# A change to a kernel

A Trainium2 kernel in raw Bass. Each change is traced through the code before it is run; then its result is given, and at the end why.

## The inputs

From the reference program:

~~~python
D_MODEL = 1024
BATCH = 1
SEQ = 512
DEPTH = 1
HEAD_DIM = 64
BRANCH_WIDTH = 8 * HEAD_DIM
RWKV_HEADS = BRANCH_WIDTH // HEAD_DIM
RWKV_WIDTH = BRANCH_WIDTH
RWKV_W_LORA = 64
RWKV_A_LORA = 64
RWKV_G_LORA = 128
RWKV_LN_EPS = 64e-5
NSA_HEADS = BRANCH_WIDTH // HEAD_DIM
NSA_KV_GROUPS = 2
NSA_WIDTH = BRANCH_WIDTH
NSA_KV_WIDTH = NSA_KV_GROUPS * HEAD_DIM
CMP_STRIDE = 16
CMP_LEN = 2 * CMP_STRIDE
CMP_HIDDEN = 256
SEL_BLOCK = 64
SEL_TOPK = 16
SEL_OVERLAP_W = (1.0, 2.0, 2.0, 2.0, 1.0)
SEL_FORCE_SCORE = 1e4
NSA_WINDOW = 512
Q_BLOCK = 128
SWA_HEADS = BRANCH_WIDTH // HEAD_DIM
SWA_KV_HEADS = 2
SWA_WIDTH = BRANCH_WIDTH
SWA_KV_WIDTH = SWA_KV_HEADS * HEAD_DIM
SWA_WINDOW = 128
REL_BUCKETS = 32
REL_MAX_DIST = 1024
FFN_HIDDEN = ((8 * D_MODEL + 3 * 256 - 1) // (3 * 256)) * 256
N_BRANCHES = 3
NORM_EPS = 1e-6
NEG_INF = -1e30
RWKV_COLS = 3 * RWKV_WIDTH + RWKV_W_LORA + RWKV_A_LORA + RWKV_G_LORA
NSA_COLS = NSA_WIDTH + 6 * NSA_KV_WIDTH + 3 * NSA_HEADS
~~~

The reference program's inputs, by name, type and shape:

~~~text
x: float32 [1, 512, 1024]
norm_pre_mix: float32 [1, 1024]
norm_post_mix: float32 [1, 1024]
norm_pre_ffn: float32 [1, 1024]
norm_post_ffn: float32 [1, 1024]
w_in: float32 [1, 1024, 6936]
rwkv_mu: float32 [1, 1792]
rwkv_w0: float32 [1, 512]
rwkv_w2: float32 [1, 64, 512]
rwkv_a0: float32 [1, 512]
rwkv_a2: float32 [1, 64, 512]
rwkv_g2: float32 [1, 128, 512]
rwkv_k_k: float32 [1, 512]
rwkv_k_a: float32 [1, 512]
rwkv_r_k: float32 [1, 8, 64]
rwkv_ln_w: float32 [1, 512]
rwkv_ln_b: float32 [1, 512]
nsa_pe_k: float32 [1, 32, 64]
nsa_pe_v: float32 [1, 32, 64]
nsa_ck_w1: float32 [1, 2048, 256]
nsa_ck_w2: float32 [1, 256, 64]
nsa_cv_w1: float32 [1, 2048, 256]
nsa_cv_w2: float32 [1, 256, 64]
swa_sinks: float32 [1, 8]
rel_bias: float32 [32, 16]
w_branch: float32 [1, 3, 512, 1024]
w_out: float32 [1, 1024, 1024]
ffn_w_gate: float32 [1, 1024, 2816]
ffn_w_up: float32 [1, 1024, 2816]
ffn_w_down: float32 [1, 2816, 1024]
~~~

## The kernel

This version passes the check below. Parts that the changes do not touch are left out, as marked.

~~~python
import numpy as np
import concourse.bass as bass
from concourse import mybir
F32 = mybir.dt.float32
F32R = mybir.dt.float32r
ALU = mybir.AluOpType
ACT = mybir.ActivationFunctionType
AX = mybir.AxisListType
T, D, P = 512, 1024, 128
HD, NH = 64, 8
BW = NH * HD
KC = D // P
# ... lines 13 to 17 left out
NCMP = T // 16 - 1
WIN = 128
C = 64
CH = 256
# ... lines 22 to 35 left out
for _name, _n in (("ident", 128), ("bones", 128), ("ones", 128), ("maskG", 128), ("maskA", C), ("m1", C),
                  ("m2", C), ("m4", C), ("m8", C), ("m16", C), ("m32", C), ("eye", C), ("reset", 512), ("sel", 32)):
# ... lines 38 to 41 left out
def constants():
    con = np.zeros((P, NCON + 4 * P), np.float32)
    s, t = np.arange(P)[:, None], np.arange(P)[None, :]
    put = lambda name, x: con.__setitem__((slice(None), slice(CON[name], CON[name] + x.shape[1])), x)
    put("ident", s == t)
    put("bones", (s // C) == (t // C))
    put("ones", np.ones((P, P)))
    put("maskG", np.where(t < C, (s % C) < (t % C), (s % C) <= (t % C)))
    r, u = s % C, np.arange(C)[None, :]
    put("maskA", r < u)
    put("eye", r == u)
    for m in (1, 2, 4, 8, 16, 32):
        put(f"m{m}", (r // (2 * m) == u // (2 * m)) & (r % (2 * m) < m) & (u % (2 * m) >= m))
    put("reset", np.broadcast_to(np.arange(T) % C != 0, (P, T)))
    head = np.arange(4)[:, None] * 2 + np.arange(P)[None, :] // HD
    put("sel", (head.T[:, :, None] == np.arange(NH)).reshape(P, 4 * NH))
    put("selT", np.pad((head.reshape(1, 4 * P) == np.arange(NH)[:, None]), ((0, P - NH), (0, 0))))
# ... lines 59 to 64 left out
        hot[32 if d < 0 or d >= WIN else int(np.searchsorted(BUCKET0, d, side="right")) - 1, 640 + x] = 1
    return con, hot
JOBS = []
for _n in range(14):
    JOBS.append(("rwkv", _n, 0, 8))
NS0 = len(JOBS)
for _n in range(11):
    JOBS.append(("nsa", _n, 0, 8))
SW0 = len(JOBS)
# ... lines 74 to 80 stand in the diff
for _n in range(8):
    JOBS.append(("cmp", _n // 4, _n % 4, 4))
CMP1 = len(JOBS)
NGG = 3
JOBS += _gates[NGA:3 * (KC - GS)]
GC0 = len(JOBS)
JOBS += _gates[3 * (KC - GS):]
MERGE0 = len(JOBS)
for _d in range(KC):
    for _b in range(3):
        JOBS.append(("branch", 3 * _d + _b, 0, 4))
OUT0 = len(JOBS)
for _n in range(KC):
    JOBS.append(("out", _n, 0, 8))
FF0 = len(JOBS)
for _f in range(NF):
    JOBS.append(("ffg", _f, 0, 8))
    JOBS.append(("ffu", _f, 0, 8))
DN0 = len(JOBS)
DPARTS = [6, 6, 5, 5]
for _d in range(KC):
    for _q in range(4):
        JOBS.append(("down", _d, _q, DPARTS[_q]))
# ... lines 104 to 117 left out
    return JOBS[n][0] == "cmp"
def group_of(n):
    return sum(not is_cmp(m) for m in range(n))
def width_of(n):
    return 8 if is_cmp(n) else JOBS[n][3]
def loaded_value(n):
    return 16 * sum(LOADS[m] for m in range(n % NRAW, n + 1, NRAW))
FILL = []
# ... lines 126 to 132 stand in the diff
STEPS = []
for _i in range(4):
    STEPS.append(("cmp", _i, 0, 0))
    STEPS += [("nsa", _i, _j, _b) for _j in range(4) for _b in range(2)]
NSA_STEPS = len(STEPS)
# ... lines 138 to 148 stand in the diff
_k = 0
for _f in FILL:
    _k += _f
    DONE.append(NS0 + int(np.sum(_ends <= _k)))
assert DONE[-1] == MERGE0
FILLED = np.cumsum(FILL)
ATT_JOB = NS0 + int(np.sum(_ends - 8 < FILLED[PT_ATT - 1] + 8))
assert all(j[3] == 8 for j in JOBS[ATT_JOB - 1:MERGE0])
# ... lines 157 to 163 left out
GROUP_END = [max(n for n in range(NST) if group_of_step(n) == o) for o in range(8)]
def build(nc, x, w_in, w_branch, w_out, w_gate, w_up, w_down, w2, a2, g2, ck1, ck2, cv1, cv2, sinks, rel_bias,
# ... lines 166 to 175 left out
    per = Region(base)
# ... lines 177 to 189 left out
    def at(name, kb, shape, dt=F32):
# ... lines 191 to 195 left out
    AR = at("AR", 52, [P, 4, 2, P])
    BK = at("BK", 56, [P, 4, 2, P])
    BKT = at("BKT", 60, [P, 2, 4, P])
    SV = at("SV", 64, [P, 2, BW])
    G = at("G", 68, [P, 2, NH, P])
    AL = at("AL", 76, [P, NH, C])
    AM = at("AM", 78, [P, 2, NH, C])
    XS = at("XS", 82, [P, NH, C])
    XC = at("XC", 84, [P, NH, C])
    UI = at("UI", 86, [P, NH, C])
    E1 = at("E1", 88, [P, 4, P])
    E2 = at("E2", 90, [P, 4, P])
    T1 = at("T1", 98, [P, 2, 4, C])
    ST = at("ST", 100, [P, 2, 4, C])
# ... lines 210 to 216 left out
    NQ = at("NQ", 110.5, [P, 10, T])
# ... lines 218 to 272 left out
    def mask(name, n=128):
        c = CON[name] - NCONP
        return MASK[:, c:c + n]
# ... lines 276 to 283 left out
    DB, R = psum[0:2], psum[2:8]
# ... lines 285 to 292 left out
    sem = lambda name: nc.alloc_semaphore(name)
    con_in, x_in, par_in, wsmall_in, hot_in = sem("con_in"), sem("x_in"), sem("par_in"), sem("wsmall_in"), sem("hot_in")
    tb_in, tbs_in, g2_in, cw2_in, rows_out = sem("tb_in"), sem("tbs_in"), sem("g2_in"), sem("cw2_in"), sem("rows_out")
    w_loaded = [sem(f"w_loaded{s}") for s in range(NRAW)]
    spill_out = [sem(f"spill_out{e}") for e in range(NSTAGE)]
    swq_in, gates_in = sem("swq_in"), [sem(f"gates_in{s}") for s in range(2)]
    w_hi, w_lo, dense_done, dense_evac = sem("w_hi"), sem("w_lo"), sem("dense_done"), sem("dense_evac")
    prow_T, prow_ok, rel_mm, rel_ok, rel_tbl = sem("prow_T"), sem("prow_ok"), sem("rel_mm"), sem("rel_ok"), sem("rel_tbl")
    rel_in, sc_used = sem("rel_in"), sem("sc_used")
    xT_done, xsq_ok, xlo_ok, xsum_ok = sem("xT_done"), sem("xsq_ok"), sem("xlo_ok"), sem("xsum_ok")
    norm_ss, norm_std, norm_rinv = sem("norm_ss"), sem("norm_std"), sem("norm_rinv")
    mixed_ok, tanh_ok, eps_ok = sem("mixed_ok"), sem("tanh_ok"), sem("eps_ok")
    zmm_done, sig_ok = sem("zmm_done"), sem("sig_ok")
    kk_raw, kk_sq, kk_ss, kk_std, kk_rinv, kk_bc, kk_ok = (sem(s) for s in (
        "kk_raw", "kk_sq", "kk_ss", "kk_std", "kk_rinv", "kk_bc", "kk_ok"))
    selt_in = sem("selt_in")
    cum_ok = sem("cum_ok")
    exp_ok, arbk_ok, ag_mm, bkend_ok, vt_T, vt_ok, bkt_T, bkt_ok = (sem(s) for s in (
# ... lines 311 to 318 stand in the diff
    xsplit_ok, cmp_read, hg_u, hg_t, hg_ok, kv_mm, kv_ok = (sem(s) for s in (
        "xsplit_ok", "cmp_read", "hg_u", "hg_t", "hg_ok", "kv_mm", "kv_ok"))
    qk_mm, sc_ok, p_exp, rd_ok, p_ok, snk_ok, p_T, pt_dve, pt_act, pv_mm, o_ev = (sem(s) for s in (
        "qk_mm", "sc_ok", "p_exp", "rd_ok", "p_ok", "snk_ok", "p_T", "pt_dve", "pt_act", "pv_mm", "o_ev"))
    zero_ok, hi_piece = sem("zero_ok"), sem("hi_piece")
    ohi_ok, olo_ok, gsig_ok, mt_ok, mhi_ok, mlo_ok = (sem(s) for s in (
        "ohi_ok", "olo_ok", "gsig_ok", "mt_ok", "mhi_ok", "mlo_ok"))
    xtok_in, gpm_in, out_t, o_sq, o_bias, o_std, ox_ok = (sem(s) for s in (
        "xtok_in", "gpm_in", "out_t", "o_sq", "o_bias", "o_std", "ox_ok"))
    x1_ok, x1T, x1_sq, x1_std, h2hi_ok, h2lo_ok, diag_ok = (sem(s) for s in (
        "x1_ok", "x1T", "x1_sq", "x1_std", "h2hi_ok", "h2lo_ok", "diag_ok"))
    ff_gate, ff_sig, ff_x, ff_hid, ff_hi, ff_lo = (sem(s) for s in (
        "ff_gate", "ff_sig", "ff_x", "ff_hid", "ff_hi", "ff_lo"))
    dn_sq, dn_sum, dn_gain, dn_T, tok_act, fin_ok, out_stored = (sem(s) for s in (
# ... lines 333 to 335 left out
    def job_sources(n):
        kind, i, part, _ = JOBS[n]
        every, full = slice(0, P), slice(0, {"cmp": CH, "out": T}.get(kind, P))
        if kind in ("nsa", "swa") and i < 4:
            c = (NSA0 if kind == "nsa" else SWA0) + HD * i
            return [(every, slice(0, HD), chunked(w_in, c, HD)), (every, slice(HD, P), chunked(w_in, c + 4 * HD, HD))]
        if kind == "rwkv":
            return [(every, full, chunked(w_in, P * i))]
        if kind == "nsa":
            return [(every, full, chunked(w_in, NSA0 + P * i))]
        if kind == "swa":
            return [(every, full, chunked(w_in, SWA0 + P * i))]
        if kind == "gate":
            return [(every, full, chunked(w_in, GATE0 + (i % 3) * D + P * (i // 3)))]
        if kind == "cmp":
            return [(every, full, chunked((ck1, cv1)[i][part * 4 * P:(part + 1) * 4 * P, :], 0, CH))]
        if kind == "branch" and i % 3 == 0:
            return [(every, full, chunked(w_branch[0], P * (i // 3)))]
        if kind == "branch":
            heads = w_branch[i % 3].rearrange("(g j d) n -> g d j n", g=2, d=HD)
            return [(slice(HD * g, HD * g + HD), full, heads[g][:, :, P * (i // 3):P * (i // 3) + P]) for g in range(2)]
        if kind == "out":
            return [(every, full, chunked(w_out, T * (i // 4), T)[:, 2 * (i % 4):2 * (i % 4) + 2, :])]
# ... lines 359 to 371 left out
    class Chain:
        def __init__(self, eng, name):
            self.eng, self.sem, self.n = eng, nc.alloc_semaphore(name), 0
        def do(self, ins):
            self.n += 1
            ins.then_inc(self.sem, 1)
        def link(self, ins):
            self.do(ins)
            self.eng.wait_ge(self.sem, self.n)
        def settle(self):
            self.eng.wait_ge(self.sem, self.n)
    block = nc.Block()
    with block:
        @block.sync
        def _(sp):
# ... lines 387 to 389 left out
            for n in range(FF0):
# ... lines 391 to 399 left out
                for d in range(GS, KC):
                    if n == MERGE0 + max(1, 3 * (d - 2)):
                        sp.wait_ge(pv_mm, NSA_STEPS)
# ... lines 403 to 439 left out
        def _(pool):
# ... lines 441 to 483 left out
            def weigh(n):
                kind, i, j, b = STEPS[n]
                pool.wait_ge(rd_ok, n + 1)
                if kind == "cmp":
                    nc_ = 8 * i + 7
                    e = ECB[:, :, :, :].rearrange("p g j c -> p (g j) c")[:, :, 0:nc_]
                    pool.tensor_tensor(e, e, CWT.unsqueeze(2).broadcast_to([P, NH, nc_]), ALU.mult).then_inc(p_ok, 1)
# ... lines 491 to 499 left out
            for n in range(NST + 3):
                if n < NST and STEPS[n][0] == "swa":
                    pool.wait_ge(p_T, n - 2)
                    pool.tensor_copy(EB[:, n % 3, :, keys_of(n):keys_of(n) + 1],
                                     NSNK[:, STEPS[n][2]:NH:4].unsqueeze(2)).then_inc(snk_ok, 1)
# ... lines 505 to 510 left out
            for u in range(4):
                if u == 2:
                    pool.wait_ge(xtok_in, 32)
                    for n in range(8):
                        t, cols = n // 2, slice(T * (n % 2), T * (n % 2) + T)
                        pool.wait_ge(ox_ok, n + 1)
                        pool.tensor_tensor(X1TOK[:, t, cols], OX[:, t % 2, cols], XTOK[:, t, cols], ALU.add).then_inc(x1_ok, 1)
# ... lines 518 to 528 left out
        def _(act):
# ... lines 530 to 534 left out
            def hi_part(n):
# ... lines 536 to 540 left out
                act.activation(split_of(n)[0][:, 0:width_of(n), :], WRAW[:, n % NRAW, 0:width_of(n), :],
                               ACT.Copy).then_inc(w_hi, 1)
            act.wait_ge(prow_ok, 2)
            for k in range(KC):
# ... lines 545 to 549 left out
                if k == 3:
# ... lines 551 to 554 left out
                    selt = con[0:NH, CON["selT"]:CON["selT"] + 4 * P].rearrange("h (m p) -> h m p", m=4)
                    act.dma_start(SELT[0][:, :, :], selt).then_inc(selt_in, 16)
                    act.dma_start(HOT[:, :], hot).then_inc(hot_in, 16)
                    act.dma_start(SNK, bass.AP(sinks.tensor, 0, [[0, P], [1, NH]])).then_inc(hot_in, 16)
# ... lines 559 to 562 left out
            for n in range(2, NS0):
# ... lines 564 to 571 left out
                if n == 12:
                    act.wait_ge(kk_ss, 1)
                    act.activation(SSUM[0:NH, :], R[5][0:NH, :], ACT.Sqrt).then_inc(kk_std, 1)
# ... lines 575 to 585 left out
            def chunk_exps(cp):
                at0 = slice(cp * P, (cp + 1) * P)
# ... lines 588 to 590 left out
            chunk_exps(0)
            for cp in range(4):
                act.wait_ge(vt_T, cp + 1)
                if cp:
                    act.wait_ge(ys_mm, 2 * cp)
                for c in range(2):
                    act.activation(SV[64:128, c, :], R[c][64:128, :], ACT.Copy).then_inc(vt_ok, 1)
                if cp < 3:
# ... lines 599 to 611 stand in the diff
                            act.activation(BKT[:, c, :, :], R[4 + c][:, :].rearrange("p (m n) -> p m n", m=4),
                                           ACT.Copy).then_inc(bkt_ok, 1)
                for c in range(2):
# ... lines 615 to 621 stand in the diff
                                   ACT.Copy).then_inc(y_ok, 1)
            act.wait_ge(ys_mm, 8)
            act.wait_ge(st_ok, 9)
            rows = bias_rows.tensor
            act.dma_start(TB[:, :, :], bass.AP(rows, 0, [[1, P], [1024, NH], [1, T]])).then_inc(tb_in, 16)
            hi_part(CMP0)
            hi_part(CMP0 + 1)
            for m in range(4):
# ... lines 630 to 641 left out
            act.activation(SSUM[0:NH, :], R[0][0:NH, :], ACT.Sqrt, scale=1.0 / HD, bias=EPSC[0:NH, 1:2]).then_inc(gn_std, 1)
# ... lines 643 to 653 left out
            act.dma_start(TBS[:, :, :], bass.AP(rows, 640, [[1, P], [1024, NH], [1, 256]])).then_inc(tbs_in, 16)
# ... lines 655 to 657 left out
            for b in range(2):
                act.activation(VT[:, b, :, :], R[2 + b][:, :].rearrange("p (a b) -> p a b", a=4),
                               ACT.Copy).then_inc(vtok_ok, 1)
            def exps(n):
# ... lines 662 to 668 left out
                if kind == "swa":
                    act.wait_ge(snk_ok, n - NSA_STEPS + 1)
# ... lines 671 to 676 left out
            def second_half(n):
# ... lines 678 to 680 left out
                act.activation(PTB[:, n % 2, 1, 0:keys_of(n)], R[3][:, 0:keys_of(n)], ACT.Copy).then_inc(pt_act, 1)
            def group_out(o):
                act.wait_ge(pv_mm, GROUP_END[o] + 1)
                act.activation(O[:, 1 + o // 4, :, P * (o % 4):P * (o % 4) + P],
                               R[4 + o % 2][:, :].rearrange("p (a b) -> p a b", a=4), ACT.Copy).then_inc(o_ev, 1)
# ... lines 686 to 693 left out
            for b in range(3):
                for m in range(4):
# ... lines 696 to 698 left out
                    act.activation(OHI[:, b, m, :], O[:, b, m, :], ACT.Copy).then_inc(ohi_ok, 1)
# ... lines 700 to 702 left out
            for d in range(KC):
# ... lines 704 to 711 left out
                act.activation(MHI[:, d, :], MT[:, d % 2, :], ACT.Copy).then_inc(mhi_ok, 1)
# ... lines 713 to 756 left out
            def hi_loop(n, i, chunks):
                act.wait_ge(w_loaded[n % NRAW], i * 16 + loaded_value(n))
                act.wait_ge(dense_done, i * 4 + (n - NSPL + 1))
                act.activation(WHI[:, n % NSPL, 0:chunks, :], WRAW[:, n % NRAW, 0:chunks, :],
                               ACT.Copy).then_inc(w_hi, 1)
            def ffn_act(f, i):
# ... lines 763 to 765 left out
                act.activation(DHI[:, bass.ds(i * 2 + f, 1), :],
                               FT[:, 3 * (f % 2) + 2, :], ACT.Copy).then_inc(ff_hi, 1)
# ... lines 768 to 792 left out
            def token_copy(at0, b, count):
                act.wait_ge(dn_T, count)
                act.activation(OTOK[:, :, at0], R[2 + b][:, :].rearrange("p (t n) -> p t n", t=4), ACT.Copy)                   .then_inc(tok_act, 1)
# ... lines 796 to 811 left out
        def _(dve):
# ... lines 813 to 818 left out
            def evac(n):
# ... lines 820 to 823 left out
                if kind in ("nsa", "swa") and i < 4:
                    dst = NQ[:, i, :] if kind == "nsa" else stage(n)
# ... lines 826 to 850 left out
            def evacs(point):
                while NS0 + state["evac"] < DONE[point]:
                    n = NS0 + state["evac"]
                    if n == CMP0:
                        chain.settle()
                    evac(n)
                    state["evac"] += 1
# ... lines 858 to 864 left out
            for k in range(KC):
# ... lines 866 to 870 left out
                else:
                    dve.wait_ge(xsum_ok, k)
                    dve.tensor_tensor(SSUM[:, :], SSUM[:, :], SQ[:, k % 2, :], ALU.add).then_inc(xsum_ok, 1)
# ... lines 874 to 877 left out
            for n in range(NS0):
# ... lines 879 to 884 left out
                dve.scalar_tensor_tensor(out=RW[:, n, :], in0=DSH[:, :], scalar=par("mu", n), in1=cur,
                                         op0=ALU.mult, op1=ALU.add).then_inc(mixed_ok, 1)
# ... lines 887 to 895 left out
                if n == 11:
                    dve.wait_ge(kk_std, 1)
                    link(dve.tensor_scalar(SSUM[0:NH, :], SSUM[0:NH, :], 1e-12, None, ALU.max))
                    dve.reciprocal(SSUM[0:NH, :], SSUM[0:NH, :]).then_inc(kk_rinv, 1)
# ... lines 900 to 905 left out
            for m in range(4):
                if m >= 2:
                    evacs(PT_UP + m)
                dve.wait_ge(sig_ok, 2 * m + 2)
                link(dve.tensor_scalar(CUM[:, m, :], CUM[:, m, :], -float(np.exp(-0.5)), None, ALU.mult))
                dve.tensor_tensor_scan(CUM[:, m, :], mask("reset", T), CUM[:, m, :], 0.0, ALU.mult, ALU.add)\
# ... lines 912 to 916 left out
                do(dve.scalar_tensor_tensor(out=RW[:, 4 + m, :], in0=DSH[:, :], scalar=1.0, in1=RW[:, 4 + m, :],
                                              op0=ALU.add, op1=ALU.mult))
                link(dve.scalar_tensor_tensor(out=AA[:, m, :], in0=KK[:, m, :], scalar=-1.0, in1=AA[:, m, :],
                                              op0=ALU.mult, op1=ALU.mult))
            evacs(PT_UP + 4)
            dve.memset(ST[:, :, :, :], 0.0).then_inc(st_ok, 1)
            def two(ap):
                return ap.rearrange("p m (c t) -> p m c t", c=2)
            def scaled_bk(cp):
                at0 = slice(cp * P, (cp + 1) * P)
                dve.wait_ge(exp_ok, 2 * cp + 2)
                if cp:
                    dve.wait_ge(bkt_T, cp)
                do(dve.tensor_tensor(BK[:, :, :, 0:C], two(AA[:, :, at0]), two(E2[:, :, :]), ALU.mult))
# ... lines 931 to 936 stand in the diff
                s = slice(cp * P, (cp + 1) * P)
                if cp:
                    dve.wait_ge(ys_mm, 2 * cp)
                do(dve.tensor_copy(PCS.rearrange("p (m c) -> p m c", c=2).unsqueeze(3), two(E1[:, :, :])[:, :, :, C - 1:C]))
                do(dve.tensor_tensor(AR[:, :, :, C:P], two(RW[:, 0:4, s]), two(E1[:, :, :]), ALU.mult))
                do(dve.tensor_tensor(AR[:, :, :, 1:C], two(KK[:, :, s])[:, :, :, 1:C], two(E1[:, :, :])[:, :, :, 0:C - 1],
                                     ALU.mult))
                dve.tensor_copy(AR[:, :, :, 0:1], two(KK[:, :, s])[:, :, :, 0:1]).then_inc(arbk_ok, 1)
# ... lines 945 to 951 stand in the diff
                            AL[64 * q:64 * q + 64, 4 * c:4 * c + 4, :],
                            R[2 + 2 * c + q][0:64, :].rearrange("p (a b) -> p a b", a=4)[:, :, 0:C],
                            mask("maskA", C)[0:64, :].unsqueeze(1).broadcast_to([64, 4, C]), ALU.mult))
                chain.settle()
                def am(lv):
                    dve.tensor_tensor(AM[:, lv % 2, :, :], AL[:, :, :], every(f"m{1 << lv}"), ALU.mult).then_inc(am_ok, 1)
                def masked(c, q):
                    dve.tensor_tensor(G[:, c, 4 * q:4 * q + 4, :], R[2 + 2 * c + q][:, :].rearrange("p (a b) -> p a b", a=4),
                                      mask("maskG").unsqueeze(1).broadcast_to([P, 4, P]), ALU.mult).then_inc(g_ok, 1)
                am(0)
                am(1)
                dve.wait_ge(am_ok, 6 * cp + 1)
# ... lines 964 to 1010 stand in the diff
            evacs(PT_GN)
            dve.wait_ge(y_ok, 8)
            for kv in range(2):
                dve.wait_ge(dense_evac, group_of(NS0 + 10) + 1)
                pe = PARC[:, PAR["pe"] + 32 * kv:PAR["pe"] + 32 * kv + 32]
                for l in range(2):
                    for g in range(2):
                        p = slice(64 * g, 64 * g + 64)
                        src = NQ[p, 4 + kv, :]
                        for half in range(2):
                            v = src[:, 16 * half:16 * half + 16 * NCMP].rearrange("p (c j l) -> p j c l", j=8, l=2)[:, :, :, l]
                            e = pe[p, :].rearrange("p (j l) -> p j l", l=2)[:, 8 * half:8 * half + 8, l:l + 1]
                            do(dve.tensor_tensor(XF[64 * l:64 * l + 64, 8 * half:8 * half + 8, g * NCMP:(g + 1) * NCMP],
                                                 v, e.broadcast_to([64, 8, NCMP]), ALU.add))
# ... lines 1025 to 1029 left out
            for m in range(4):
                dve.wait_ge(gn_mean, m + 1)
                dve.scalar_tensor_tensor(out=TMP[:, m, :], in0=R[m][:, :], scalar=-1.0 / HD, in1=KK[:, m, :],
                                         op0=ALU.mult, op1=ALU.add).then_inc(gn_c, 1)
# ... lines 1034 to 1037 left out
            evacs(PT_GN + 1)
            gn_bonus(1)
            evacs(PT_GN + 2)
            dve.wait_ge(gn_std, 1)
            dve.reciprocal(SSUM[0:NH, :], SSUM[0:NH, :]).then_inc(gn_rinv, 1)
# ... lines 1043 to 1048 left out
            evacs(PT_GN + 3)
            for m in range(4):
                dve.wait_ge(gn_aff, m + 1)
                dve.wait_ge(gn_b, m + 1)
                link(dve.tensor_tensor(AA[:, m, :], AA[:, m, :], TMP[:, m, :], ALU.add))
# ... lines 1054 to 1074 left out
            def scores(n):
# ... lines 1076 to 1079 left out
                if kind == "cmp":
# ... lines 1081 to 1096 left out
                    dve.tensor_tensor(e, e, CMAX.unsqueeze(2).broadcast_to([P, NH, nc_]), ALU.subtract).then_inc(sc_ok, 2)
                    return
                w, tiles = keys_of(n), TB if kind == "nsa" else TBS
                for g in range(2):
                    h = j + 4 * g
                    first = 3e38 if kind == "nsa" else NSNK[:, h:h + 1]
                    dve.tensor_tensor_reduce(EB[:, n % 3, g, 0:w], R[g][:, 0:w], bias_of(tiles, h, w - 1, w),
                                             -1.0, first, ALU.add, ALU.min, STAT[:, n % 4, g:g + 1]).then_inc(sc_ok, 1)
            def weights(n):
                kind, i, j, b = STEPS[n]
                dve.wait_ge(p_exp, n + 1)
                if kind == "cmp":
# ... lines 1109 to 1112 left out
                    dve.tensor_tensor(CWT, CWT, GLT[:, i, 0:NH], ALU.mult).then_inc(rd_ok, 1)
# ... lines 1114 to 1165 left out
            dve.tensor_scalar(OBIAS, OSS[:, 0:4], 1.0 / D, EPS, ALU.mult, ALU.add).then_inc(o_bias, 1)
# ... lines 1167 to 1215 left out
            with dve.Fori(0, KC // 2) as i:
                for b in range(2):
                    dve.wait_ge(dn_sq, i * 2 + (b + 1))
                    dve.tensor_tensor(SSUM[:, :], SSUM[:, :], SQ[:, 0, :], ALU.add).then_inc(dn_sum, 1)
                    dve.wait_ge(dn_T, i * 2 + (b + 1))
                    gain = PARC[:, bass.ds(i * 2 + (PAR["g_post_ffn"] + b), 1)]
                    dve.tensor_tensor(OF[:, b, :], DB[b][:, :], gain.broadcast_to([P, T]), ALU.mult).then_inc(dn_gain, 1)
# ... lines 1223 to 1225 left out
            for n in range(8):
# ... lines 1227 to 1229 left out
                dve.scalar_tensor_tensor(out=OTOK[:, t, cols], in0=OTOK[:, t, cols], scalar=RTOK[:, t:t + 1],
                                         in1=X1TOK[:, t, cols], op0=ALU.mult, op1=ALU.add).then_inc(fin_ok, 1)
        @block.tensor
        def _(pe):
            dense = {"n": 0, "k": 0}
            def rhs(n, k):
                kind, i, part, _ = JOBS[n]
                if kind == "cmp":
                    kv, c = i, 4 * part + k
                    return XHI[:, kv, c, :], XLO[:, kv, c, :]
                if kind == "branch":
                    return OHI[:, i % 3, k, :], OLO[:, i % 3, k, :]
                return HHI[:, k, :], HLO[:, k, :]
# ... lines 1243 to 1247 left out
            def cmp_product(n, k, hi, lo, start, stop):
                dst, cols = R[5][0:2 * NCMP, 0:CH], slice(2 * k, 2 * k + 2)
# ... lines 1250 to 1279 left out
            def fill(point):
                steps(FILL[point])
# ... lines 1282 to 1308 left out
            for m in range(4):
                pe.wait_ge(kk_sq, m + 1)
                last = pe.matmul(R[5][0:NH, :], mask("sel", 32)[:, NH * m:NH * m + NH], TMP[:, m, :], start=m == 0, stop=m == 3)
# ... lines 1312 to 1315 left out
            for m in range(4):
                last = pe.matmul(R[m][:, :], SELT[0][:, m, :], SSUM[0:NH, :], start=True, stop=True)
# ... lines 1318 to 1321 left out
            for m in range(4):
# ... lines 1323 to 1327 left out
                fill(PT_UP + m)
            pe.wait_ge(sig_ok, 8)
            fill(PT_UP + 4)
            def values_T(cp):
                flat = RW[:, :, :].rearrange("p a t -> p (a t)")
                for c in range(2):
                    for m in range(4):
                        at0 = (8 + m) * T + cp * P + c * C - C
                        last = tr(R[c][:, m * P:(m + 1) * P], flat[:, at0:at0 + P])
                last.then_inc(vt_T, 1)
            pe.wait_ge(st_ok, 1)
            values_T(0)
            half = [slice(0, 64), slice(64, 128)]
            for cp in range(4):
                pt = PT_CP[cp]
                fill(pt)
                pe.wait_ge(arbk_ok, cp + 1)
                if cp:
                    pe.wait_ge(y_ok, 2 * cp)
                    pe.wait_ge(st_ok, 2 * cp + 1)
                for c in range(2):
                    for h in range(NH):
                        q, m = h % 2, h // 2
                        last = pe.matmul(R[2 + 2 * c + q][:, m * P:(m + 1) * P], BK[half[q], m, c, :], AR[half[q], m, c, :],
# ... lines 1352 to 1420 stand in the diff
                        for q in range(2):
                            h = 2 * m + q
                            last = pe.matmul(R[2][half[q], m * C:(m + 1) * C], BKT[:, c, m, half[q]],
                                             SV[:, c, h * HD:(h + 1) * HD], start=True, stop=True)
                    last.then_inc(s_mm, 1)
                    for m in range(4):
                        for q in range(2):
                            h = 2 * m + q
                            last = pe.matmul(R[4 + c][half[q], m * C:(m + 1) * C], SV[:, c, h * HD:(h + 1) * HD],
                                             G[:, c, 4 * q + m, C:P], start=False, stop=True, skip_group_check=True)
# ... lines 1431 to 1437 stand in the diff
            for m in range(4):
                pe.matmul(R[m][:, :], bones, KK[:, m, :], start=True, stop=True).then_inc(gn_mean, 1)
            def gn_bonus(m):
                pe.wait_ge(gn_bp, m + 1)
                if m:
                    pe.wait_ge(gn_b, m)
                pe.matmul(R[4][:, :], bones, CUM[:, m, :], start=True, stop=True).then_inc(gn_bmm, 1)
            gn_bonus(0)
            fill(PT_GN + 1)
            gn_bonus(1)
            fill(PT_GN + 2)
            for m in range(4):
                pe.wait_ge(gn_sq, m + 1)
                last = pe.matmul(R[0][0:NH, :], mask("sel", 32)[:, NH * m:NH * m + NH], KK[:, m, :], start=m == 0, stop=m == 3)
            last.then_inc(gn_var, 1)
            gn_bonus(2)
            fill(PT_GN + 3)
# ... lines 1455 to 1457 left out
            for m in range(4):
                pe.matmul(R[m][:, :], SELT[1][:, m, :], SSUM[0:NH, :], start=True, stop=True).then_inc(gn_bc, 1)
# ... lines 1460 to 1463 left out
            fill(PT_GN + 4)
            fill(PT_GN + 5)
# ... lines 1466 to 1665 left out
    one = lambda name: a[name][0]
# ... lines 1667 to 1686 left out
~~~

## The check

Each version is built for the chip and then run in the instruction-level simulator with its race detector on. The run must end, and the outputs must be finite and agree with the reference within bounds. A version can fail by a data race, a semaphore race, a deadlock, NaN or inf, wrong values, a read of memory that it has not written, or a refusal by the build. The simulator fills memory that was never written with NaN and refuses most reads of bytes that still belong to an earlier tile. The race detector takes semaphore waits and drains, with what follows from them, as order. Queue order serves between TensorE's matmuls and transposes, except in the row-tile case below; on another engine it does not order a compute instruction's write after an earlier compute instruction's read, whatever the distance. It also counts as data races, when nothing orders them, two engines on one PSUM bank and 32-partition quadrant, reads included; two matmuls from different row tiles of one tiling mode into one bank and quadrant; and two Pool instructions in which different Q7 cores both read or both write the same 16 partitions, the cores being counted from each operand's start partition. A wait on an engine's compute instruction covers its earlier compute instructions. Most reads of SBUF or PSUM bytes last written under another tensor's name are refused, padding included.

## Change 1, to the kernel above

~~~diff
--- before.py
+++ after.py
@@ -74,7 +74,7 @@
 for _n in range(6):
     JOBS.append(("swa", _n, 0, 8))
 GS = 3
-NGA = 5
+NGA = 1
 _gates = [("gate", _i, 0, 8) for _i in list(range(3 * GS, 3 * KC)) + list(range(3 * GS))]
 JOBS += _gates[:NGA]
 CMP0 = len(JOBS)
@@ -126,7 +126,7 @@
 PT_UP = len(FILL); FILL += [3, 3, 3, 3, 8]
 PT_CP = []
 for _cp in range(4):
-    PT_CP.append(len(FILL)); FILL += [5 if _cp == 0 else 2, 6] + [1, 1] * 5 + [1, 1, 1, 1, 4]
+    PT_CP.append(len(FILL)); FILL += [5 if _cp == 0 else 2, 4, 4] + [0] * 4 + [1, 1, 1, 1, 1, 4]
 _left = 8 * (CMP0 - NS0) - sum(FILL)
 assert _left >= 0, _left
 PT_GN = len(FILL); FILL += [3, _left - 3, 16, 16, 8, 8 * (NGG - 1)]
@@ -138,11 +138,11 @@
 for _i in range(4):
     STEPS += [("swa", _i, _j, 2) for _j in range(4)]
 NST = len(STEPS)
-PT_ATT = len(FILL); FILL += [2] * (NSA_STEPS + 3)
+PT_ATT = len(FILL); FILL += [3] * (NSA_STEPS + 3)
 _ends = np.cumsum([j[3] for j in JOBS[NS0:MERGE0]])
 _rest = _ends[-1] - sum(FILL)
 _rest -= 8
-FILL += [2 * (_rest // (2 * (NST - NSA_STEPS)))] * (NST - NSA_STEPS)
+FILL += [_rest // (NST - NSA_STEPS)] * (NST - NSA_STEPS)
 FILL[-1] += _ends[-1] - 8 - sum(FILL)
 PT_SPLIT = len(FILL); FILL += [8]
 DONE = []
@@ -311,8 +311,8 @@
         "exp_ok", "arbk_ok", "ag_mm", "bkend_ok", "vt_T", "vt_ok", "bkt_T", "bkt_ok"))
     am_ok, x0_ok, xc0_ok, g_ok, u_mm, ui_ok, xc_mm, xs_mm, xc_ok, xs_ok = (sem(s) for s in (
         "am_ok", "x0_ok", "xc0_ok", "g_ok", "u_mm", "ui_ok", "xc_mm", "xs_mm", "xc_ok", "xs_ok"))
-    t1_mm, t1_ok, sa_mm, sa_dve, sa_act, s_mm, ys_mm, y_ok, st_ok = (sem(s) for s in (
-        "t1_mm", "t1_ok", "sa_mm", "sa_dve", "sa_act", "s_mm", "ys_mm", "y_ok", "st_ok"))
+    tv_mm, t1_mm, t1_ok, sa_mm, sa_dve, sa_act, s_mm, ys_mm, y_ok, st_ok = (sem(s) for s in (
+        "tv_mm", "t1_mm", "t1_ok", "sa_mm", "sa_dve", "sa_act", "s_mm", "ys_mm", "y_ok", "st_ok"))
     gn_mean, gn_c, gn_sq, gn_var, gn_std, gn_bp, gn_bmm, gn_b, gn_rinv, gn_bc, gn_n, gn_aff, gn_ok = (sem(s) for s in (
         "gn_mean", "gn_c", "gn_sq", "gn_var", "gn_std", "gn_bp", "gn_bmm", "gn_b", "gn_rinv", "gn_bc", "gn_n", "gn_aff", "gn_ok"))
     vtok_T, vtok_ok, gl_ok, gl_T, glt_ok = (sem(s) for s in ("vtok_T", "vtok_ok", "gl_ok", "gl_T", "glt_ok"))
@@ -599,13 +599,15 @@
                     act.wait_ge(arbk_ok, cp + 1)
                     chunk_exps(cp + 1)
                 for lv in range(1, 6):
-                    if lv < 5:
-                        act.wait_ge(xc_mm, 4 * cp + lv)
-                        act.activation(XC[:, :, :], R[1][:, :].rearrange("p (a b) -> p a b", a=NH),
-                                       ACT.Copy).then_inc(xc_ok, 1)
-                    act.wait_ge(xs_mm, 5 * cp + lv)
-                    act.activation(XS[:, :, :], R[2][:, :].rearrange("p (a b) -> p a b", a=NH),
-                                   ACT.Copy).then_inc(xs_ok, 1)
+                    for c in range(2):
+                        slots = slice(4 * c, 4 * c + 4)
+                        if lv < 5:
+                            act.wait_ge(xc_mm, 8 * cp + 2 * (lv - 1) + c + 1)
+                            act.activation(XC[:, slots, :], R[c][:, 256:512].rearrange("p (a b) -> p a b", a=4),
+                                           ACT.Copy).then_inc(xc_ok, 1)
+                        act.wait_ge(xs_mm, 10 * cp + 2 * (lv - 1) + c + 1)
+                        act.activation(XS[:, slots, :], R[2 + c][:, 0:256].rearrange("p (a b) -> p a b", a=4),
+                                       ACT.Copy).then_inc(xs_ok, 1)
                     if lv == 4:
                         act.wait_ge(bkt_T, cp + 1)
                         for c in range(2):
@@ -615,7 +617,7 @@
                     g = 2 * cp + c
                     act.wait_ge(sa_mm, g + 1)
                     act.activation(SV[0:64, c, :].rearrange("p (m q i) -> p m q i", q=2, i=HD)[:, :, 1, :],
-                                   R[1][0:64, 0:256].rearrange("p (m i) -> p m i", m=4), ACT.Copy).then_inc(sa_act, 1)
+                                   R[3][0:64, 0:256].rearrange("p (m i) -> p m i", m=4), ACT.Copy).then_inc(sa_act, 1)
                     act.wait_ge(ys_mm, g + 1)
                     t0 = cp * P + c * C
                     act.activation(KK[:, :, t0:t0 + C], R[4 + c][:, 0:256].rearrange("p (a b) -> p a b", a=4),
@@ -931,6 +933,7 @@
                 do(dve.tensor_tensor(BK[:, :, :, C:P], two(RW[:, 4:8, at0]), two(E2[:, :, :]), ALU.mult))
             blocks = lambda ap: ap.rearrange("p (a b) -> p a b", b=C)
             every = lambda name: mask(name, C).unsqueeze(1).broadcast_to([P, NH, C])
+            eyes = mask("eye", C).unsqueeze(1).broadcast_to([P, 4, C])
             scaled_bk(0)
             for cp in range(4):
                 pt = PT_CP[cp]
@@ -945,7 +948,7 @@
                 evacs(pt)
                 dve.wait_ge(ag_mm, cp + 1)
                 if cp:
-                    dve.wait_ge(xs_ok, 5 * cp)
+                    dve.wait_ge(xs_ok, 10 * cp)
                 for c in range(2):
                     for q in range(2):
                         do(dve.tensor_tensor(
@@ -964,47 +967,49 @@
                 if cp:
                     dve.wait_ge(sa_mm, 2 * cp)
                 dve.tensor_tensor(XS[:, :, :], AM[:, 0, :, :], every("eye"), ALU.add).then_inc(x0_ok, 1)
-                dve.wait_ge(u_mm, 6 * cp + 1)
-                dve.tensor_tensor(XC[:, :, :], blocks(R[0][:, :]), every("eye"), ALU.add).then_inc(xc0_ok, 1)
+                for c in range(2):
+                    dve.wait_ge(u_mm, 12 * cp + c + 1)
+                    dve.tensor_tensor(XC[:, 4 * c:4 * c + 4, :], blocks(R[c][:, 0:256]), eyes, ALU.add).then_inc(xc0_ok, 1)
                 masked(0, 0)
+                masked(0, 1)
                 evacs(pt + 1)
+                evacs(pt + 2)
                 for lv in range(1, 6):
-                    dve.wait_ge(u_mm, 6 * cp + lv + 1)
-                    if lv > 1:
-                        dve.wait_ge(xs_mm, 5 * cp + lv - 1)
-                    dve.tensor_tensor(UI[:, :, :], blocks(R[0][:, :]), every("eye"), ALU.add).then_inc(ui_ok, 1)
+                    for c in range(2):
+                        dve.wait_ge(u_mm, 12 * cp + 2 * lv + c + 1)
+                        if lv > 1:
+                            dve.wait_ge(xs_mm, 10 * cp + 2 * (lv - 2) + c + 1)
+                        dve.tensor_tensor(UI[:, 4 * c:4 * c + 4, :], blocks(R[c][:, 0:256]), eyes, ALU.add).then_inc(ui_ok, 1)
                     if lv < 5:
                         am(lv + 1)
-                    if lv == 1:
-                        masked(0, 1)
-                        masked(1, 0)
-                    if lv == 2:
-                        masked(1, 1)
+                    if lv < 3:
+                        masked(1, lv - 1)
+                    if lv == 3:
                         chain.settle()
+                        dve.wait_ge(g_ok, 4 * cp + 4)
                         dve.tensor_tensor(BK[:, :, :, :].rearrange("p m c n -> p (m c) n"),
                                           BK[:, :, :, :].rearrange("p m c n -> p (m c) n"),
                                           PCS.unsqueeze(2).broadcast_to([P, NH, P]), ALU.mult).then_inc(bkend_ok, 1)
-                    evacs(pt + 2 + 2 * (lv - 1))
-                    evacs(pt + 3 + 2 * (lv - 1))
+                evacs(pt + 7)
                 for c in range(2):
                     g = 2 * cp + c
                     dve.wait_ge(t1_mm, g + 1)
-                    dve.tensor_copy(T1[:, c, :, :], R[3][:, 256 * c:256 * c + 256].rearrange("p (a b) -> p a b", a=4)).then_inc(t1_ok, 1)
+                    dve.tensor_copy(T1[:, c, :, :], R[c][:, 0:256].rearrange("p (a b) -> p a b", a=4)).then_inc(t1_ok, 1)
                     dve.wait_ge(st_ok, g + 1)
                     link(dve.tensor_tensor(ST[:, (g + 1) % 2, :, :], ST[:, g % 2, :, :],
                                            PCS.rearrange("p (m c) -> p m c", c=2)[:, :, c:c + 1].broadcast_to([P, 4, C]),
                                            ALU.mult))
-                    evacs(pt + 12 + 2 * c)
+                    evacs(pt + 8 + 2 * c)
                     dve.wait_ge(sa_mm, g + 1)
                     dve.tensor_copy(SV[0:64, c, :].rearrange("p (m q i) -> p m q i", q=2, i=HD)[:, :, 0, :],
-                                    R[0][0:64, 0:256].rearrange("p (m i) -> p m i", m=4)).then_inc(sa_dve, 1)
+                                    R[2][0:64, 0:256].rearrange("p (m i) -> p m i", m=4)).then_inc(sa_dve, 1)
                     if c == 0 and cp < 3:
                         scaled_bk(cp + 1)
-                    evacs(pt + 13 + 2 * c)
+                    evacs(pt + 9 + 2 * c)
                     dve.wait_ge(s_mm, g + 1)
                     dve.tensor_tensor(ST[:, (g + 1) % 2, :, :], ST[:, (g + 1) % 2, :, :],
                                       R[2][:, 0:256].rearrange("p (a b) -> p a b", a=4), ALU.add).then_inc(st_ok, 1)
-                evacs(pt + 16)
+                evacs(pt + 12)
             for m in range(4):
                 dve.scalar_tensor_tensor(out=CUM[:, m, :], in0=RW[:, m, :], scalar=par("r_k", m), in1=RW[:, 4 + m, :],
                                          op0=ALU.mult, op1=ALU.mult).then_inc(gn_bp, 1)
@@ -1352,69 +1357,73 @@
                                          start=True, stop=True)
                 last.then_inc(ag_mm, 1)
                 fill(pt + 1)
-                def pairs(dst, lhsT, rhs):
-                    for j in range(NH):
+                def pairs(dst, c, lhsT, rhs):
+                    for m in range(4):
                         for p in half:
-                            last = pe.matmul(dst[p, j * C:(j + 1) * C], lhsT[p, j, :], rhs(p, j), start=True, stop=True)
+                            last = pe.matmul(dst[p, m * C:(m + 1) * C], lhsT[p, 4 * c + m, :], rhs(p, 4 * c + m), start=True, stop=True)
                     return last
                 pe.wait_ge(am_ok, 6 * cp + 1)
-                pe.wait_ge(vt_ok, 2 * cp + 1)
-                pairs(R[0], AM[:, 0, :, :], lambda p, j: mask("eye", C)[p, :]).then_inc(u_mm, 1)
+                pe.wait_ge(vt_ok, 2 * cp + 2)
+                for c in range(2):
+                    pairs(R[c][:, 0:256], c, AM[:, 0, :, :], lambda p, j: mask("eye", C)[p, :]).then_inc(u_mm, 1)
+                fill(pt + 2)
                 for lv in range(1, 6):
                     pe.wait_ge(am_ok, 6 * cp + lv + 1)
-                    if lv == 1:
-                        pe.wait_ge(xc0_ok, cp + 1)
-                    else:
-                        pe.wait_ge(xc_ok, 4 * cp + lv - 1)
-                    pairs(R[0], AM[:, lv % 2, :, :], lambda p, j: XC[p, j, :]).then_inc(u_mm, 1)
-                    fill(pt + 2 + 2 * (lv - 1))
-                    pe.wait_ge(ui_ok, 5 * cp + lv)
-                    if lv == 1:
-                        pe.wait_ge(x0_ok, cp + 1)
-                        pe.wait_ge(vt_ok, 2 * cp + 2)
-                        pe.wait_ge(g_ok, 4 * cp + 1)
-                    else:
-                        pe.wait_ge(xs_ok, 5 * cp + lv - 1)
-                    if lv < 5:
-                        pairs(R[1], XS, lambda p, j: UI[p, j, :]).then_inc(xc_mm, 1)
-                    pairs(R[2], UI, lambda p, j: XS[p, j, :]).then_inc(xs_mm, 1)
-                    if lv == 3:
+                    for c in range(2):
+                        if lv == 1:
+                            pe.wait_ge(xc0_ok, 2 * cp + c + 1)
+                        else:
+                            pe.wait_ge(xc_ok, 8 * cp + 2 * (lv - 2) + c + 1)
+                        pairs(R[c][:, 0:256], c, AM[:, lv % 2, :, :], lambda p, j: XC[p, j, :]).then_inc(u_mm, 1)
+                    for c in range(2):
+                        pe.wait_ge(ui_ok, 10 * cp + 2 * (lv - 1) + c + 1)
+                        if lv == 1:
+                            pe.wait_ge(x0_ok, cp + 1)
+                            pe.wait_ge(g_ok, 4 * cp + 2)
+                        else:
+                            pe.wait_ge(xs_ok, 10 * cp + 2 * (lv - 2) + c + 1)
+                        if lv < 5:
+                            pairs(R[c][:, 256:512], c, XS, lambda p, j: UI[p, j, :]).then_inc(xc_mm, 1)
+                        pairs(R[2 + c][:, 0:256], c, UI, lambda p, j: XS[p, j, :]).then_inc(xs_mm, 1)
+                    if lv == 4:
                         pe.wait_ge(bkend_ok, cp + 1)
                         pe.wait_ge(g_ok, 4 * cp + 4)
                         for c in range(2):
                             for m in range(4):
                                 last = tr(R[4 + c][:, m * P:(m + 1) * P], BK[:, m, c, :])
                         last.then_inc(bkt_T, 1)
-                        for c in range(2):
-                            for m in range(4):
-                                for q in range(2):
-                                    h = 2 * m + q
-                                    pe.matmul(R[3][half[q], (4 * c + m) * C:(4 * c + m + 1) * C], G[64:128, c, 4 * q + m, 0:C],
-                                              SV[64:128, c, h * HD:(h + 1) * HD], start=c == 0 and m == 0, stop=False,
-                                              skip_group_check=True)
-                    fill(pt + 3 + 2 * (lv - 1))
+                for c in range(2):
+                    for m in range(4):
+                        for q in range(2):
+                            h = 2 * m + q
+                            last = pe.matmul(R[c][half[q], m * C:(m + 1) * C], G[64:128, c, 4 * q + m, 0:C],
+                                             SV[64:128, c, h * HD:(h + 1) * HD], start=m == 0, stop=False,
+                                             skip_group_check=True)
+                last.then_inc(tv_mm, 1)
+                fill(pt + 7)
+                pe.wait_ge(tv_mm, cp + 1)
                 pe.wait_ge(bkt_ok, 2 * cp + 2)
                 for c in range(2):
                     g = 2 * cp + c
                     pe.wait_ge(st_ok, g + 1)
                     for m in range(4):
                         for p in half:
-                            last = pe.matmul(R[3][p, (4 * c + m) * C:(4 * c + m + 1) * C], AR[p, m, c, 0:C], ST[p, g % 2, m, :],
+                            last = pe.matmul(R[c][p, m * C:(m + 1) * C], AR[p, m, c, 0:C], ST[p, g % 2, m, :],
                                              start=False, stop=True, skip_group_check=True)
                     last.then_inc(t1_mm, 1)
                     for m in range(4):
                         for p in half:
                             pe.matmul(R[4 + c][p, m * C:(m + 1) * C], ST[p, g % 2, m, :], AR[p, m, c, C:P],
                                       start=m == 0, stop=False, skip_group_check=True)
-                    fill(pt + 12 + 2 * c)
+                    fill(pt + 8 + 2 * c)
                     pe.wait_ge(t1_ok, g + 1)
-                    pe.wait_ge(xs_ok, 5 * cp + 5)
+                    pe.wait_ge(xs_ok, 10 * cp + 10)
                     for m in range(4):
                         for q in range(2):
-                            last = pe.matmul(R[q][0:64, m * C:(m + 1) * C], XS[half[q], 4 * c + m, :], T1[half[q], c, m, :],
+                            last = pe.matmul(R[2 + q][0:64, m * C:(m + 1) * C], XS[half[q], 4 * c + m, :], T1[half[q], c, m, :],
                                              start=True, stop=True)
                     last.then_inc(sa_mm, 1)
-                    fill(pt + 13 + 2 * c)
+                    fill(pt + 9 + 2 * c)
                     pe.wait_ge(sa_dve, g + 1)
                     pe.wait_ge(sa_act, g + 1)
                     for m in range(4):
@@ -1431,7 +1440,7 @@
                     last.then_inc(ys_mm, 1)
                 if cp < 3:
                     values_T(cp + 1)
-                fill(pt + 16)
+                fill(pt + 12)
             fill(PT_GN)
             pe.wait_ge(y_ok, 8)
             pe.wait_ge(st_ok, 9)
~~~

### Trace

1. Hunks in order.
 - `NGA` 5→1: four gate jobs move from before the cmp jobs to after them.
 - `PT_CP` gets 13 entries per `cp` instead of 17.
 - `PT_ATT` gives 3 per step; the tail rounding is dropped.
 - `tv_mm` is a new semaphore.
 - ACT copies XC and XS per half `c`, from R[c][:,256:512] and R[2+c][:,0:256]; `sa_act` reads R[3].
 - DVE adds `eyes`, splits xc0 and UI by `c`, reorders `masked`, moves the BK scaling to lv 3, and reads T1 from R[c] and sa from R[2].
 - PE splits `pairs` by `c`, moves the BK transposes to lv 4, puts the G·SV product after the levels in R[0]/R[1], and puts sa in R[2+q].

2. Fill arithmetic. CMP0−NS0 = 11+6+1 = 18 jobs, 144 steps. The FILL prefix is 20 + 22 + 3·19 = 99. `_left` = 45, so the assert holds. PT_GN is [3,42,16,16,8,16]; 144 is reached at PT_GN+1, so cmp fills exactly PT_GN+2 and +3. The sum is 200. Attention adds 39·3 = 117, giving 317. The total is 17·8+24·8+32 = 360, so `_rest` = 35 and 35//16 = 2. The last entry grows by 3, and PT_SPLIT adds 8: 360. `DONE[-1] == MERGE0` holds. ATT_JOB−1 lies past the cmp jobs, so its assert holds.

3. Do indices and calls match? Entries are pt..pt+2, four zeros at pt+3..6, then pt+7..12. PE calls pt, +1, +2, +7, +8, +9, +10, +11, +12; DVE calls `evacs` at the same points. Every nonzero entry is consumed.

4. Is NS0+10 evacuated before the XF read? DVE waits `dense_evac` after `evacs(PT_GN)`. Steps by then are 102, and job NS0+10 ends at 88, so DVE has already evacuated it.

5. Does the larger attention rate move the kept gates earlier over live buffers? Job GC0 starts at 288 and ends at 296. Before: 232+2k = 296 at k = 32. Now: 200+3k = 296 at k = 32. Its evacuation falls at the same step. The left-out attention lines that supply the split weights cannot be traced.

6. Counts for u. Each `cp` makes 2+10 = 12 increments. xc0 waits 12cp+c+1; UI at lv waits 12cp+2lv+c+1: for cp=0, lv=1, 3 and 4; for cp=3, lv=5, 47 and 48, the last two. xc: 8 per `cp`; at lv=2 PE waits `xc_ok` 8cp+1, 8cp+2. xs: 10 per `cp`; at lv=5 PE waits 10cp+7, 10cp+8, and sa waits 10cp+10. ui: 10cp+2(lv−1)+c+1. All agree with their producers.

7. Banks R[0]/R[1] in a level. PE writes u into R[0], then R[1], while DVE reads R[0]. xc c=0 goes into R[0] only after `ui_ok` for c=0, while DVE may read R[1]. The ACT read of R[0][:,256:512] is closed by `xc_ok` before the next u there. u0 follows `vt_ok` 2cp+2, so both V copies are finished. No two engines meet on a bank.

8. Banks R[2]/R[3]. xs c=0 overwrites R[2] and c=1 R[3]. These still hold AG products for `masked(0,0)` and `masked(0,1)`, both issued before the level loop; PE waits `g_ok` 4cp+2 at lv 1. That covers the AL reads too. Later xs writes wait `xs_ok` of the same half. `masked(1,·)` reads R[4] and R[5], which the transposes overwrite only after `g_ok` 4cp+4.

9. SBUF reuse. AM[0] is read by the XS addition on DVE and rewritten by `am(2)` on the same queue: is that ordered? `am(2)` follows a wait for u at lv 1, which PE issued after `xc0_ok`, a later DVE instruction than the addition; so it is ordered. UI halves wait `xs_mm` of the previous level. XC halves are rewritten by ACT after `xc_mm`, behind the u that read them. XS at a new `cp` waits `xs_ok` 10cp and `sa_mm` 2cp.

10. BK scaling. `chain.settle()` covers PCS and BK, `ag_mm` the earlier PE reads. `bkend_ok` at DVE lv 3 precedes PE's wait at lv 4. ACT waits `bkt_T` after its lv 4 copies, so PE lv 5 is already served with `xs_ok`. `scaled_bk(cp+1)` waits `bkt_T`, so BK is not rewritten early.

11. Row tiles, the sharpest place. G[64:128] is row tile 64 and writes both halves of R[c], where row tile 0 last wrote u and xc in partitions 0–63. u at lv 5 is complete through `ui_ok`, xc at lv 4 through `xc_ok`. Then AR[0:64] on row tile 0 accumulates into the same quadrants row tile 64 wrote. `pe.wait_ge(tv_mm, cp + 1)` orders it; all those products share one row tile and the increment is on the last. The Trainium skill's PSUM page says different row tiles on one bank must be synchronised by software, and this wait does so.

12. Accumulation. `start=m == 0` for each q clears the bank's bits in that half's quadrants; m = 1..3 find them clear and overwrite. R[0] and R[1] then receive no other start before AR adds: y and transposes use R[4+c], sa and s use R[2]/R[3]. By the skill's zero-region rule the partial sums survive.

13. sa and s. sa with q=1 is row tile 64 into R[3][0:64], where xs c=1 wrote from row tile 0; `xs_ok` 10cp+10 proves that complete. s overwrites R[2] after `sa_dve`; for c=1, sa in R[2] follows `st_ok` 2cp+2, whose DVE addition read s. `values_T(cp+1)` reuses R[0]/R[1] after `t1_ok`. The next AG writes R[2..5] after `y_ok`, `st_ok`, and the already met `sa_act`.

14. Deadlock. DVE meets `evacs(pt+2)` before lv 1; PE's `fill(pt+2)` needs no lv 1 result. `evacs(pt+7)` waits for a fill ahead of PE's `st_ok` wait, needing only items DVE has issued. No cycle appears in the printed order.

15. New operands are PSUM fp32 reads by ACT and DVE with one PSUM input, shapes [P,4,64] throughout. One semaphore is added. The riskiest new access is AR's accumulation into R[c], closed by `tv_mm`. The residual doubt is the unseen split-weight schedule under the new fills. The forecast is a pass.

Verdict before the run: it passes the check (chance of passing: 77 in 100).

### Result

The version passed the check. It also gave the right result on a Trainium2 chip.

## Why change 1 passed

A near version failed with a data race:

~~~text
PsumBankConflict: PSUM bank conflict (core 0): PE WRITE(ps2) and the earlier PE WRITE(ps2) both use PSUM bank 2, partitions 0-31, and nothing orders them: the earlier instruction is PE instruction #768 and engine PE is only synchronized with PE instructions through #745. PSUM collision: two Tensor Engine matmuls from different row tiles (stationary operands at SBUF partitions 64 and 0, tiling mode 64x64) write the same PSUM bank quadrant (partitions 0-63 and 0-63) without ordering. The PE array runs different row tiles of one tiling mode concurrently; on trn2 this is NRT error 1004 (PSUM_COLLISION) at 4 or more fp32 columns per matmul and silently wrong sums at 1-2 columns.
[cut]
~~~

From that version to this one (the hunks that bear on the fault; 2 others are left out):

~~~diff
--- before.py
+++ after.py
@@ -312,6 +312,6 @@
     am_ok, x0_ok, xc0_ok, g_ok, u_mm, ui_ok, xc_mm, xs_mm, xc_ok, xs_ok = (sem(s) for s in (
         "am_ok", "x0_ok", "xc0_ok", "g_ok", "u_mm", "ui_ok", "xc_mm", "xs_mm", "xc_ok", "xs_ok"))
-    t1_mm, t1_ok, sa_mm, sa_dve, sa_act, s_mm, ys_mm, y_ok, st_ok = (sem(s) for s in (
-        "t1_mm", "t1_ok", "sa_mm", "sa_dve", "sa_act", "s_mm", "ys_mm", "y_ok", "st_ok"))
+    tv_mm, t1_mm, t1_ok, sa_mm, sa_dve, sa_act, s_mm, ys_mm, y_ok, st_ok = (sem(s) for s in (
+        "tv_mm", "t1_mm", "t1_ok", "sa_mm", "sa_dve", "sa_act", "s_mm", "ys_mm", "y_ok", "st_ok"))
     gn_mean, gn_c, gn_sq, gn_var, gn_std, gn_bp, gn_bmm, gn_b, gn_rinv, gn_bc, gn_n, gn_aff, gn_ok = (sem(s) for s in (
         "gn_mean", "gn_c", "gn_sq", "gn_var", "gn_std", "gn_bp", "gn_bmm", "gn_b", "gn_rinv", "gn_bc", "gn_n", "gn_aff", "gn_ok"))
@@ -1396,7 +1397,10 @@
                         for q in range(2):
                             h = 2 * m + q
-                            pe.matmul(R[c][half[q], m * C:(m + 1) * C], G[64:128, c, 4 * q + m, 0:C],
-                                      SV[64:128, c, h * HD:(h + 1) * HD], start=m == 0, stop=False,
-                                      skip_group_check=True)
+                            last = pe.matmul(R[c][half[q], m * C:(m + 1) * C], G[64:128, c, 4 * q + m, 0:C],
+                                             SV[64:128, c, h * HD:(h + 1) * HD], start=m == 0, stop=False,
+                                             skip_group_check=True)
+                last.then_inc(tv_mm, 1)
+                fill(pt + 7)
+                pe.wait_ge(tv_mm, cp + 1)
                 pe.wait_ge(bkt_ok, 2 * cp + 2)
                 for c in range(2):
~~~

The easiest place to break is the new position of the `G[64:128, ...]` by `SV[64:128, ...]` products. They use row tile 64, yet write both halves of `R[0]` and `R[1]`. The next PE group adds `AR[p, m, c, 0:C]` there, and its lower half is row tile 0 writing partitions 0-63 again.

The deciding rule comes from the message and from the PSUM page: two matmuls from different row tiles of one tiling mode may not write one bank and quadrant without ordering. `pe.wait_ge(tv_mm, cp + 1)` supplies the order, since `tv_mm` is raised by the last of the products.

The near version lacks that increment and wait. Its message names stationary operands at partitions 64 and 0, bank 2 (`ps2`, which is `R[0]`), and PE synchronized only through #745 while the earlier write is #768. In the code printed here only the `G` products write partitions 0-63 of `R[0]` with a stationary operand at partition 64, and the `AR` products are the row tile 0 writes that follow them, so the pair is a `G` product and an `AR` product after it. At `c == 0`, which is the `R[0]` case, `bkt_ok` and `st_ok` do not cover the `G` products.

In the kernel before the change these products went into `R[3]` at `lv == 3`. Later `u_mm` to `ui_ok` round trips covered them before the `AR` products.

The TensorE page says matmuls complete in program order. The message and the PSUM page still treat row tiles as concurrent, so queue order does not serve here.

The trace in hindsight. The forecast was right. Step 11 decided it: it found row tile 64 followed by row tile 0 on `R[c]` and closed it with the `tv_mm` wait, which the near version's message confirms.

Step 15 is false in "shapes [P,4,64] throughout": the moved sa reads, `R[2][0:64, 0:256]` and `R[3][0:64, 0:256]`, are [64, 4, 64].

The recounts of steps 2, 5 and 6 hold: 99, 45, 200, 317, 35 and 360; 296 at k = 32 both before and after; waits 47 and 48 at the last level.

Step 5 rested on left-out lines for the split weights. The pass settles that doubt, and the deadlock doubt of step 14, for the simulator; the chip run reports a right result.

To carry over. When matmuls whose stationary operand starts at partition 64 are moved directly before matmuls of the same tiling mode starting at partition 0 that write the same PSUM bank and quadrant, look for a wait that covers the first group's completion, or an explicit drain, between them, because waits on other engines' unrelated work do not cover it.
